# A change to a kernel

A Trainium2 kernel in raw Bass. Each change is traced through the code before it is run; then its result is given, and at the end why.

## The inputs

From the reference program:

~~~python
D_MODEL = 1024
BATCH = 1
SEQ = 512
DEPTH = 2
MLA_HEADS = 8
MLA_NOPE = 64
MLA_ROPE = 32
MLA_V = 64
Q_LORA = 384
KV_LORA = 256
MLA_WIDTH = MLA_HEADS * MLA_V
DIL_PAIRS = ((128, 1), (512, 4), (2048, 16))
DIL_GROUPS = 3
DIL_HEADS = 8
DIL_HD = 64
DIL_WIDTH = DIL_HEADS * DIL_HD
ROT_DIM = DIL_HD // 4
MIX_WIDTH = MLA_WIDTH + DIL_WIDTH
ROPE_THETA = 500000.0
Q_BLOCK = 128
EPS = 1e-6
IN_SPLITS = (Q_LORA, KV_LORA, MLA_ROPE, MLA_WIDTH, 3 * DIL_GROUPS * DIL_WIDTH, DIL_WIDTH)
IN_WIDTH = Q_LORA + KV_LORA + MLA_ROPE + MLA_WIDTH + 3 * DIL_GROUPS * DIL_WIDTH + DIL_WIDTH
GRID_W = 64
CTX_LEN = 256
N_Q_HEADS = 8
N_KV_HEADS = 2
HEAD_DIM = 64
Q_PER_KV = N_Q_HEADS // N_KV_HEADS
ATTN_WIDTH = N_Q_HEADS * HEAD_DIM
KV_WIDTH = N_KV_HEADS * HEAD_DIM
ROPE_THETA_2 = 10000.0
POOL_WINDOWS = (2, 4, 8, 16)
POOL_GROUP = 128
POOL_WIDTH = POOL_GROUP * len(POOL_WINDOWS)
SG_GROUPS = 4
SG_GROUP_WIDTH = 128
SG_CHUNK = 128
SG_WIDTH = SG_GROUPS * SG_GROUP_WIDTH
CONV_K = 3
def setup_inputs(seed=0):
    out = dict(first_inputs(seed))
    for name, value in second_inputs(seed + 1).items():
        if name != "x":
            out[name + "_2"] = value
    return out
def setup_inputs(seed=0):
    import zlib
    import numpy as np
    out = dict(_drawn_inputs(seed))
    spreads = {}
    factors = {'norm_g': 8.0,
     'q_norm_g': 8.0,
     'kv_norm_g': 8.0,
     'ctx_2': 5.451,
     'q_gain_2': 8.0,
     'k_gain_2': 8.0,
     'sg_gain_2': 4.651,
     'router_g_b_2': 20.897,
     'router_e_b_2': 22.484,
     'sg_b_2': 3.356}
    for name, (base, spread) in spreads.items():
        noise = np.random.default_rng([zlib.crc32(name.encode()), seed]).standard_normal(out[name].shape)
        drawn = base * np.exp(spread * noise) if base else spread * noise
        out[name] = __import__('jax').numpy.asarray(drawn.astype(out[name].dtype))
    for name, factor in factors.items():
        out[name] = (out[name] * factor).astype(out[name].dtype)
    return out
~~~

## The kernel

This version passes the check below. Parts that the changes do not touch are left out, as marked.

~~~python
import concourse.bass as bass
import numpy as np
from concourse import mybir
from contextlib import ExitStack
F32 = mybir.dt.float32
BF16 = mybir.dt.bfloat16
I32 = mybir.dt.int32
ALU = mybir.AluOpType
ACT = mybir.ActivationFunctionType
AX = mybir.AxisListType
ds = bass.ds
P = 128
S, D = 512, 1024
NT, KD = S // P, D // P
DEPTH = 2
EPS = 1e-6
Q_LORA, KV_LORA, ROPE_M = 384, 256, 32
# ... lines 18 to 29 left out
MODW = 6 * D
MCH = 256
# ... lines 32 to 42 left out
X_AT, XN_AT, W_AT, ARENA_AT = 0, 4096, 8192, 32768
POOL_WORDS = 46176
def first_block(nc, d, keep, stack, sems):
    ident, prmT, gB, mT, ones, eps = (keep[n] for n in ("ident", "prmT", "gB", "mT", "ones", "eps"))
    psA, psT, psSO = (keep[n] for n in ("psA", "psT", "psSO"))
    psS, psO = psSO[:, 0:3, :].rearrange("p a n -> p (a n)"), psSO[:, 3, :]
    def sb(name, shape, dt=F32):
        return stack.enter_context(nc.sbuf_tensor(name, shape, dt))
    def sem(name):
        return sems.enter_context(nc.semaphore(name))
    pool_mem = keep["pool_mem"]
# ... lines 54 to 69 left out
    mixT = by(at(ARENA_AT + 1120, 4096), KD)
# ... lines 71 to 181 left out
    QK_SLOT = (((1, 0, 1, 2), (2, 0, 2, 2), (1, 0, 1, 3)), ((2, 0, 2, 3), (1, 0, 1, 4), (2, 0, 2, 4)),
               ((1, 0, 1, 5), (1, 2048, 3, 1), (2, 0, 2, 5)), ((1, 0, 1, 6), (1, 2048, 3, 2), (2, 0, 2, 6)))
    engines = {}
# ... lines 185 to 189 left out
    if True:
        @on("sync")
        def _(sp):
            def load(slot, src, n):
                sp.dma_start(ring[slot][:, 0:n], src).then_inc(w_loaded[slot], 16)
            def gate_cols(src):
                sp.dma_start(ring[0][:, 3072:4096], src).then_inc(gw_loaded, 16)
            def queries_keys(L, hp, g):
                slot, at, loaded, _ = QK_SLOT[hp][g]
                sp.dma_start(ring[slot][:, at:at + 2048], d["w_qk"][L, hp, g]).then_inc(w_loaded[loaded], 16)
# ... lines 200 to 293 left out
            sp.dma_start(fg, d["final_g"].partition_broadcast(P)).then_inc(fg_loaded, 16)
# ... lines 295 to 303 left out
            for i, col in enumerate(GATE_COL):
                sp.dma_start(wm_flat[:, D * i:D * i + D], d["macc"][:, col:col + D]).then_inc(gates_loaded, 16)
# ... lines 306 to 311 left out
        def _(pool):
# ... lines 313 to 335 left out
            pairs = MODW // (2 * MCH)
# ... lines 337 to 344 left out
            pool.dma_start(ys, qtab[:].rearrange("p (o h) n -> p o (h n)", o=1).to_broadcast(list(ys.shape))).then_inc(ys_filled, 16)
            pool.wait_ge(ys_filled, 16)
        @on("tensor")
        def _(pe):
# ... lines 349 to 382 left out
            def project_qk(L, hp, g, c):
                slot, at, loaded, count = QK_SLOT[hp][g]
# ... lines 385 to 387 left out
            def project_v(L, hp, t):
                slot, count = (0, 2 + hp) if hp else (2, 1)
                pe.wait_ge(w_loaded[slot], 16 * (LOADS[slot] * L + count))
# ... lines 391 to 432 left out
            def dil_scores(L, hp, t):
# ... lines 434 to 442 left out
                score(1, 1024, 0, slice(0, S)).then_inc(s_ready, 1)
# ... lines 444 to 446 left out
            def dil_values(L, hp, t):
# ... lines 448 to 453 left out
                chunks = []
# ... lines 455 to 586 left out
        def _(act):
# ... lines 588 to 609 left out
            def latent_out(L, c, t):
                col, cols, normed = ((0, 384, Q_LORA), (384, 288, KV_LORA))[c]
# ... lines 612 to 615 left out
                nc.scalar.activation(cTP[:, t, col:col + cols], bank[:, 0:cols], ACT.Copy).then_inc(pa_copied[n % 2], 1)
# ... lines 617 to 709 left out
        def _(dve):
# ... lines 711 to 736 left out
            def hT_half(L, t):
# ... lines 738 to 740 left out
                nc.vector.tensor_tensor(hT[:, 4:KD, tile(t)], psT[:, 1, :].rearrange("p (k n) -> p k n", k=4),
                                        gain.to_broadcast([P, 4, P]), ALU.mult).then_inc(turned_copied[1], 1)
# ... lines 743 to 749 left out
            def rotated(hp, g, c):
# ... lines 751 to 754 left out
                nc.vector.tensor_tensor(out, out, swapped[:], ALU.add).then_inc(qk_roped, 1)
# ... lines 756 to 767 left out
            def gated_out(L, k, gate, n):
                dve.wait_ge(o_ready, 2 * (8 * L + k + 1))
                dve.wait_ge(*copied_of(PA * L + n))
                nc.vector.tensor_tensor(spread(mixT[:, k, :], L), by_tile(psO), by_tile(gate), ALU.mult).then_inc(o_copied, 1)
# ... lines 772 to 774 left out
            def fold_columns():
# ... lines 776 to 778 left out
                for c in range(4):
                    for b in range(4):
                        own, here = slice(32 * b, 32 * b + 32), slice(32 * c, 32 * c + 32)
# ... lines 782 to 807 left out
            for L in range(DEPTH):
# ... lines 809 to 862 left out
                for hp in range(4):
                    for t in range(NT):
                        m = 16 + 4 * hp + t
                        dve.wait_ge(s_ready, 2 * (STEPS * L + m) + 2)
                        for h in range(2):
# ... lines 868 to 871 left out
                            dve.sem_inc(negm_ready, 1)
                        if t == 0 and hp == 0:
                            gated_out(L, 3, gate_a[:, 1, :], PA_MLA[3] + 2)
                        elif t == 0:
                            dve.wait_ge(o_ready, 2 * (8 * L + 4 + hp))
                            nc.vector.tensor_copy(spread(mixT[:, 3 + hp, :], L), by_tile(psO)).then_inc(o_copied, 1)
# ... lines 878 to 903 left out
                def added(t, half):
# ... lines 905 to 907 left out
                    nc.vector.tensor_tensor(piece, piece, psA[:, half, :], ALU.add).then_inc(pa_copied[half], 1)
# ... lines 909 to 950 left out
EXPERTS, EG, D_EXP = 16, 4, 256
EXP_BUFS = 4
TOP = 2
CHUNKS = (TOP * S + EXPERTS * (P - 1)) // P
THR = CHUNKS + 1
def second_block(nc, d, keep, stack, sems):
    ident, prmT, gB, mT, ones, eps = (keep[n] for n in ("ident", "prmT", "gB", "mT", "ones", "eps"))
    psA, psT, psSO = (keep[n] for n in ("psA", "psT", "psSO"))
    psS, psO = psSO[:, 0:2, :], psSO[:, 2:4, :]
    def sb(name, shape, dt=F32):
        return stack.enter_context(nc.sbuf_tensor(name, shape, dt))
    def sem(name):
        return sems.enter_context(nc.semaphore(name))
    pool_mem = keep["pool_mem"]
# ... lines 965 to 969 left out
    mixT = flat_mix.rearrange("p (k n) -> p k n", k=KD)
    flat_aT = pool_mem[:, W_AT + 20480:W_AT + 24576]
    aT = flat_aT.rearrange("p (k n) -> p k n", k=KD)
    arena = pool_mem[:, ARENA_AT:ARENA_AT + 13408]
    def part(at, *shape):
        n = 1
        for s in shape:
            n *= s
        v = arena[:, at:at + n]
        if len(shape) == 2:
            return v.rearrange("p (a b) -> p a b", a=shape[0])
        if len(shape) == 3:
            return v.rearrange("p (a b c) -> p a b c", a=shape[0], b=shape[1])
        return v
# ... lines 984 to 1001 left out
    zc = part(10240, 4, S + 2)
    sgw, sggain = part(12296, 4, P), part(12808, 512)
    xg, xgT, ysb = part(0, 2, D), part(2048, 2, KD, P), part(4096, 2, D)
    ygat = part(0, TOP, NT, D)
    sg, hid, hidT = part(8192, 2, D_EXP), part(8704, 2, D_EXP), part(9216, 2, D_EXP)
    tab_at = 9728
    tri, low16, iota = part(tab_at, P), part(tab_at + P, EXPERTS, EXPERTS), part(tab_at + P + 256, P)
    thr, tokid = part(tab_at + 2 * P + 256, THR), part(tab_at + 2 * P + 256 + THR, TOP * NT)
    cno = part(tab_at + 2 * P + 264 + THR, THR)
# ... lines 1011 to 1017 stand in the diff
    selsum = part(tmp_at + 400 + 16 * THR, NT + 1, EXPERTS)
    nch, incl, excl = part(tmp_at + 272, EXPERTS), part(tmp_at + 288, EXPERTS), part(tmp_at + 304, EXPERTS)
    slot, ge_sum = part(tmp_at + 320, TOP * NT), part(tmp_at + 328, TOP * NT)
# ... lines 1021 to 1035 stand in the diff
    rtw = sb("rtw", [P, DEPTH, KD, EG + EXPERTS])
    rtb = sb("rtb", [P, DEPTH, EG + EXPERTS])
    poolw = sb("poolw", [P, 4, P])
# ... lines 1039 to 1047 left out
    gmax = sb("gmax", [P, NT])
# ... lines 1049 to 1051 left out
    ehot = sb("ehot", [P, 2, NT, EG])
    esel = sb("esel", [P, NT, EG])
# ... lines 1054 to 1057 left out
    idx = sb("idx", [P, CHUNKS + 3], I32)
# ... lines 1059 to 1061 left out
    waited = keep["waited"]
# ... lines 1063 to 1066 left out
    sgw_loaded = sem("sgw_loaded")
    counts_loaded = sem("counts_loaded")
    wo_loaded = [sem(f"wo_loaded{i}") for i in range(2)]
# ... lines 1070 to 1075 left out
    a_ready = sem("a_ready")
# ... lines 1077 to 1091 left out
    r_ready = sem("r_ready")
    r_exp = sem("r_exp")
    r_exps = sem("r_exps")
    mt_loaded = sem("mt_loaded")
    xs_stored = sem("xs_stored")
    sel_ready = sem("sel_ready")
    cnt_ready = sem("cnt_ready")
# ... lines 1099 to 1104 stand in the diff
            return [[sem(f"{name}{l}_{b}") for b in range(n)] for l in range(DEPTH)]
        return [sem(f"{name}{l}") for l in range(DEPTH)]
    exp_loaded = per_layer("exp_loaded", EXP_BUFS)
# ... lines 1108 to 1132 left out
    A_KV, A_CTX, A_POOL, A_PY, A_ODD, A_S = 4, 8, 10, 14, 18, 38
    def chunks(eng):
        return eng.value_load(plan[0:1, CHUNKS + 3:], min_val=EXPERTS, max_val=CHUNKS)
    def rows(ap):
        return ap.rearrange("a p k n -> p (a k) n")
    keep.update(w_q=w_q, w_kv=w_kv, w_p=w_p, cx=cx, mbrow=mbrow)
    engines = {}
# ... lines 1140 to 1156 left out
    def mean_square(act, i, src, junk, done):
        nc.scalar.activation(junk, src, ACT.Square, accum_out=ss2[:, i:i + 1])
        act.drain()
        nc.scalar.activation(rms2[:, i:i + 1], ss2[:, i:i + 1], ACT.Sqrt, scale=1.0 / D, bias=eps[:]).then_inc(done, 1)
# ... lines 1161 to 1188 left out
    keep.update(turn_tile=turn_rows_of, square_tile=square_tile, square_context=square_context, modulated_low=modulated_low,
                modulated_high=modulated_high, norm_residual=norm_residual)
    if True:
        @on("sync")
        def _(sp):
            sp.wait_ge(xf_ready, NT)
            sp.dma_start(rope2[:], d["rope_2"]).then_inc(tab_loaded, 16)
            for i, n in enumerate(("q_gain", "k_gain")):
                sp.dma_start(gains[:, i, :], d[n].partition_broadcast(P)).then_inc(tab_loaded, 16)
            for l in range(DEPTH):
                sp.dma_start(rtw[:, l], d["router_w"][l].rearrange("(k p) n -> p k n", p=P)).then_inc(tab_loaded, 16)
                sp.dma_start(rtb[:, l, :], d["router_b"][l].partition_broadcast(P)).then_inc(tab_loaded, 16)
            sp.dma_start(poolw[:], d["pool_w"].rearrange("g c d -> c g d")).then_inc(tab_loaded, 16)
# ... lines 1202 to 1225 stand in the diff
                    for b in range(EXP_BUFS):
                        c = EXP_BUFS * i + b
# ... lines 1228 to 1236 stand in the diff
            sp.wait_ge(moe_done, 1)
            sp.dma_start(wslot(4096 * ODD_SLOT[0]), w_i[:, :, 0:512]).then_inc(wodd_loaded[ODD_SLOT[0]], 16)
            for t in range(NT):
                sp.wait_ge(yg_loaded[t], 32)
            for c in range(1, 4):
                sp.dma_start(wslot(4096 * ODD_SLOT[c]), w_i[:, :, 512 * c:512 * c + 512]).then_inc(wodd_loaded[ODD_SLOT[c]], 16)
# ... lines 1243 to 1248 stand in the diff
                sp.wait_ge(h_ready, NT + t + 1)
                sp.dma_start(d["out"][t * P:(t + 1) * P, :], h[:, t, :]).then_inc(stored, 16)
            sp.wait_ge(stored, 16 * NT)
        @on("gpsimd")
        def _(pool):
# ... lines 1254 to 1257 left out
            for g, w in enumerate(POOL_W):
# ... lines 1259 to 1269 left out
                nc.gpsimd.tensor_tensor(pbuf[:, g, PAD:PAD + S], sums[:, b, 0:S], pbuf[:, g, PAD:PAD + S],
                                        ALU.subtract).then_inc(pooled, 1)
            def experts(l):
                def gather(c, b):
                    nc.gpsimd.tensor_copy(idx1[:, b:b + 1], idx[:, ds(c, 1)]).then_inc(idx_moved[l], 1)
                    pool.wait_ge(idx_moved[l], c - 1)
# ... lines 1276 to 1287 stand in the diff
                        with pool.If(c + 2 < n):
                            pool.wait_ge(xt_ready[l][1], c + 1)
                            pool.sem_inc(waited, 1)
                            gather(c + 2, b)
                pool.wait_ge(y_stored[l], 16 * n + 16)
                pool.sem_inc(waited, 1)
                for t in range(NT):
                    for i in range(TOP):
# ... lines 1296 to 1304 left out
        def _(pe):
            def turn(n, blocks):
                turn_blocks(pe, n, blocks)
            def fill(n, width, pairs):
                if n >= 2:
                    pe.wait_ge(a_copied, n - 1)
                for i, (lhs, rhs) in enumerate(pairs):
                    m = nc.tensor.matmul(psA[:, n % 2, 0:width], lhs, rhs, start=(i == 0), stop=(i == len(pairs) - 1))
# ... lines 1313 to 1324 stand in the diff
                for t in range(NT):
                    for half, (w, wait) in enumerate(halves):
                        n = 2 * t + half
                        if n >= 2:
                            pe.wait_ge(y2_added, 8 * l + n - 1)
                        for k in range(KD):
                            m = nc.tensor.matmul(psA[:, half, :], mixT[:, k, tile(t)], w[:, k, :],
                                                 start=(k == 0), stop=(k == KD - 1))
                        m.then_inc(y2_ready, 1)
                    if t >= 1:
# ... lines 1335 to 1342 stand in the diff
                pe.wait_ge(sel_ready, l + 1)
                flat_sum = selsum.rearrange("p t e -> p (t e)")
                every = (NT + 1) * EXPERTS
                for s in range(NT + 1):
                    at = s * EXPERTS
# ... lines 1348 to 1356 stand in the diff
                    pe.wait_ge(xg_loaded[l][b], 16 * use)
                    for half in range(2):
                        if not first:
# ... lines 1360 to 1371 left out
                def turn_hidden(c, b):
                    pe.wait_ge(hid_ready[l], c + 1)
                    for k in range(2):
                        m = nc.tensor.transpose(psS[:, b, tile(k)], hid[:, b, tile(k)], ident[:])
                    m.then_inc(ht_ready[l], 1)
                def down(c, b, w):
                    pe.wait_ge(ht_copied[l], c + 1)
                    for half in range(2):
                        pe.wait_ge(yc_copied[l], 2 * c + half + 1)
                        for k in range(2):
                            m = nc.tensor.matmul(psO[:, half, :], hidT[:, b, tile(k)],
# ... lines 1383 to 1390 stand in the diff
                with pe.Fori(0, (CHUNKS + 1) // EXP_BUFS) as i:
                    for w in range(EXP_BUFS):
                        c, b = EXP_BUFS * i + w, w % 2
# ... lines 1394 to 1406 left out
                pe.sem_inc(moe_done, 1)
# ... lines 1408 to 1446 left out
            pe.wait_ge(a_copied, A_PY)
# ... lines 1448 to 1490 left out
            pe.wait_ge(tab_loaded, 16 * 8)
            for g in range(4):
                pe.wait_ge(pooled, g + 1)
# ... lines 1494 to 1501 stand in the diff
                fill(A_ODD + t, 512, [(aT[:, k, tile(t)], wslot(4096 * ODD_SLOT[0])[:, k, :]) for k in range(KD)])
            turn_tile(T_ODD, N_ODD, 0)
# ... lines 1504 to 1510 left out
            pe.wait_ge(sgw_loaded, 32)
# ... lines 1512 to 1514 left out
            for c, slot in enumerate(ODD_SLOT):
                if c == 0:
                    continue
                pe.wait_ge(wodd_loaded[slot], 32 if c == 4 else 16)
# ... lines 1519 to 1527 left out
            for t in range(NT):
# ... lines 1529 to 1532 left out
                m.then_inc(a_ready, 1)
# ... lines 1534 to 1539 left out
            out_product(1, ((wslot(0), lambda: pe.wait_ge(wodd_loaded[0], 32)),
                            (wslot(4096), lambda: pe.wait_ge(wodd_loaded[1], 32))))
            experts(1)
        @on("scalar")
        def _(act):
            def copy_out(n, out, src, func=ACT.Copy, **kw):
                act.wait_ge(a_ready, n + 1)
# ... lines 1547 to 1550 left out
            def experts(l, mul, shift):
# ... lines 1552 to 1572 left out
                act.sem_inc(y_stored[l], 16)
                act.wait_ge(plan_ready, l + 1)
# ... lines 1575 to 1591 left out
            for n in range(NT + CT):
                bank = psA[:, n % 2, :]
                act.wait_ge(a_ready, A_KV + n + 1)
# ... lines 1595 to 1598 left out
            act.sem_inc(n_rms, CT)
# ... lines 1600 to 1627 left out
            def values_out(j):
                act.wait_ge(o2_ready, NT * j + NT)
                nc.scalar.activation(mixT[:, j, :], psO[:, j % 2, :], ACT.Copy).then_inc(o2_copied, 1)
# ... lines 1631 to 1651 left out
            for t in range(NT):
                act.wait_ge(a_ready, A_ODD + 4 + t + 1)
# ... lines 1654 to 1665 left out
            for t in range(NT):
                act.wait_ge(a_ready, A_S + t + 1)
# ... lines 1668 to 1673 left out
        def _(dve):
            def modulated(first, out, width, mul, shift):
                for k in range(KD):
                    dve.wait_ge(t_ready, first + k + 1)
                    nc.vector.tensor_scalar(out[:, k, :], psT[:, (first + k) % 2, 0:width], amul[:, mul, k:k + 1],
                                            mT[:, shift + k:shift + k + 1], ALU.mult, ALU.add).then_inc(t_copied, 1)
# ... lines 1680 to 1682 left out
            def col(x, n=EG):
                return x.rearrange("p (t o) -> p t o", o=1).to_broadcast([P, NT, n])
            def add_output(l, mul, shift, lows):
                for t in range(NT):
                    for half in range(2):
# ... lines 1688 to 1692 left out
                        nc.vector.tensor_tensor(piece, piece, tmp, ALU.add).then_inc(y2_added, 1)
# ... lines 1694 to 1697 left out
            def first_hot(hot):
                nc.vector.tensor_tensor(prio_hot, hot, first4.rearrange("p (o n) -> p o n", o=1).to_broadcast([P, NT, EG]), ALU.mult)
                dve.drain()
                nc.vector.tensor_reduce(left[:], prio_hot, AX.X, ALU.max)
                dve.drain()
                nc.vector.tensor_tensor(hot, prio_hot, col(left[:]), ALU.is_equal)
# ... lines 1704 to 1709 stand in the diff
                dve.drain()
                nc.vector.tensor_reduce(gmax[:], lg[:, :, 0:EG], AX.X, ALU.max)
                dve.drain()
                nc.vector.tensor_tensor(ghot[:], lg[:, :, 0:EG], col(gmax[:]), ALU.is_equal)
                nc.vector.tensor_tensor(gexp[:], lg[:, :, 0:EG], col(gmax[:]), ALU.subtract).then_inc(r_exp, 1)
                dve.drain()
                first_hot(ghot[:])
                e4 = lg[:, :, EG:].rearrange("p t (g e) -> p t g e", g=EG)
                g4 = ghot[:, :, :].rearrange("p t (g o) -> p t g o", o=1).to_broadcast([P, NT, EG, EG])
                nc.vector.tensor_tensor(prod[:], e4, g4, ALU.mult)
# ... lines 1720 to 1746 stand in the diff
                    nc.vector.tensor_tensor(ehot[:, i], ehot[:, i], eexp[:], ALU.mult)
                dve.drain()
                nc.vector.tensor_reduce(wts[:], ehot[:], AX.X, ALU.add)
                dve.drain()
                nc.vector.tensor_tensor(left[:], wts[:, 0, :], wts[:, 1, :], ALU.add)
                dve.drain()
                nc.vector.tensor_tensor(gsum[:], gsum[:], left[:], ALU.mult)
                dve.drain()
                nc.vector.reciprocal(left[:], gsum[:])
                dve.drain()
# ... lines 1757 to 1762 stand in the diff
                out = big[:, 0:EXPERTS * (NT - 1)].rearrange("p (e j) -> p e j", e=EXPERTS)
                nc.vector.tensor_tensor(out, last.rearrange("p (e o) -> p e o", o=1).to_broadcast([P, EXPERTS, NT - 1]),
                                        thr[:, 1:NT].rearrange("p (o j) -> p o j", o=1).to_broadcast([P, EXPERTS, NT - 1]), ALU.is_gt)
                dve.drain()
                nc.vector.tensor_reduce(nch, out, AX.X, ALU.add)
                dve.drain()
                out = big[:, 0:EXPERTS * EXPERTS].rearrange("p (e j) -> p e j", e=EXPERTS)
                nc.vector.tensor_tensor(out, low16, nch.rearrange("p (o j) -> p o j", o=1).to_broadcast([P, EXPERTS, EXPERTS]), ALU.mult)
                dve.drain()
                nc.vector.tensor_reduce(incl, out, AX.X, ALU.add)
                dve.drain()
                out = big[:, 0:THR * EXPERTS].rearrange("p (c e) -> p c e", c=THR)
                nc.vector.tensor_tensor(out, cno.rearrange("p (c o) -> p c o", o=1).to_broadcast([P, THR, EXPERTS]),
                                        incl.rearrange("p (o e) -> p o e", o=1).to_broadcast([P, THR, EXPERTS]), ALU.is_ge)
                nc.vector.tensor_scalar(plan[:, CHUNKS + 3:], incl[:, EXPERTS - 1:EXPERTS], float(EXPERTS), None, ALU.add)
                nc.vector.tensor_tensor(excl, incl, nch, ALU.subtract)
                dve.drain()
                nc.vector.tensor_reduce(past[:, 0, :], out, AX.X, ALU.add)
# ... lines 1781 to 1786 stand in the diff
                dve.drain()
                nc.vector.scalar_tensor_tensor(at_slot, at_slot, float(P), cnt[:, 0:NT, :], ALU.mult, ALU.add)
                dve.drain()
                nc.vector.tensor_tensor(at_slot, at_slot, eno.rearrange("p (o e) -> p o e", o=1).to_broadcast([P, NT, EXPERTS]), ALU.add)
                dve.drain()
                out = big[:, 0:TOP * NT * EXPERTS]
                for i in range(TOP):
                    nc.vector.tensor_tensor(out[:, i * 64:(i + 1) * 64], sel[:, i, :], at_slot.rearrange("p t e -> p (t e)"), ALU.mult)
# ... lines 1795 to 1818 stand in the diff
                    dve.wait_ge(xt_ready[l][1], c + 1)
                    for k in range(4, KD):
                        m = nc.vector.tensor_scalar(xgT[:, b, k, :], psT[:, 1, (k - 4) * P:(k - 3) * P], amul[:, mul, k:k + 1],
                                                    mT[:, shift + k:shift + k + 1], ALU.mult, ALU.add)
# ... lines 1823 to 1826 left out
                def hidden_out(c, b):
                    dve.wait_ge(ht_ready[l], c + 1)
                    nc.vector.tensor_copy(hidT[:, b, :], psS[:, b, 0:D_EXP]).then_inc(ht_copied[l], 1)
# ... lines 1830 to 1835 left out
                dve.sem_inc(yc_copied[l], 2)
# ... lines 1837 to 1865 left out
            for t in range(NT):
                dve.wait_ge(sq_ready, t + 1)
                nc.vector.tensor_reduce(ssh[:, 10 * t:10 * t + 10], heads(sq[:, t % 2, :], 10), AX.X, ALU.add).then_inc(sq_used, 1)
            dve.wait_ge(sq_ready, 5)
            nc.vector.tensor_reduce(ssh[:, 40:44], heads(sq[:, 0, 0:CT * P], 4), AX.X, ALU.add).then_inc(sq_used, 1)
# ... lines 1871 to 1901 left out
            dve.sem_inc(qk_ready, 1)
# ... lines 1903 to 1908 left out
            def maximum(u):
# ... lines 1910 to 1916 left out
                dve.sem_inc(negm2_ready, 1)
# ... lines 1918 to 1955 left out
            dve.wait_ge(sgw_loaded, 32)
# ... lines 1957 to 1964 left out
            dve.wait_ge(a_copied, A_ODD + 20)
# ... lines 1966 to 1978 left out
            for g in range(4):
                nc.vector.tensor_tensor(mixT[:, 4 + g, :], hx[:, g, :], bg[:, g, :], ALU.mult).then_inc(yd_ready, 1)
# ... lines 1981 to 1990 left out
def layouts(inputs):
# ... lines 1992 to 1998 left out
    def tables(positions, dim, theta):
        c, s = rope(positions, dim, theta)
        both = np.stack([np.concatenate([c, c], -1), np.concatenate([-s, s], -1)])
# ... lines 2002 to 2012 left out
    out = {
# ... lines 2014 to 2019 left out
        "rope_2": axial, "pool_counts": (np.float32(1.0) / counts.astype(np.float32)),
        "final_g": f["final_g"],
        "mod_b_gates": f["mod_b_2"].reshape(2, 6, 1024)[:, [2, 5]].reshape(1, 4, 1024),
        "mod_w": f["mod_w_2"],
    }
    rows128, thr = np.arange(128), 24
    both = lambda a: np.broadcast_to(a, (128, a.shape[-1]))
    out["moe_tab"] = np.concatenate([
        rows128[:, None] < rows128[None, :],
# ... lines 2029 to 2035 stand in the diff
        out[n] = f[n + "_2"][0]
    paired = np.arange(512).reshape(2, 4, 64).transpose(1, 0, 2).reshape(-1)
    out["even_w_in"] = np.concatenate([out["even_w_in"][:, paired], out["even_w_in"][:, 512:]], 1)
    out["even_w_out"] = np.concatenate([out["even_w_out"][paired], out["even_w_out"][512:]], 0)
    for n in ("q_gain", "k_gain", "sg_gain"):
        out[n] = f[n + "_2"].reshape(-1)
    gate_up = np.concatenate([f["w_gate_2"], f["w_up_2"]], -1)
    out["w_gu"] = gate_up.reshape(2, 16, 8, 128, 512).transpose(0, 1, 3, 2, 4)
# ... lines 2044 to 2072 left out
def program(nc, d, out):
# ... lines 2074 to 2078 left out
    with ExitStack() as both:
        def sb(name, shape):
            return both.enter_context(nc.sbuf_tensor(name, shape, F32))
# ... lines 2082 to 2086 left out
            "pool_mem": sb("pool_mem", [P, POOL_WORDS]),
# ... lines 2088 to 2096 left out
        for name in ("waited", "xf_ready", "gates_loaded", "mb_loaded", "folded", "mod_ready", "gb_ready", "gb_copied", "cx_loaded",
                     "c_rms"):
            keep[name] = both.enter_context(nc.semaphore(name))
        keep["wi_loaded"] = [both.enter_context(nc.semaphore(f"wi_loaded{i}")) for i in range(3)]
# ... lines 2101 to 2137 left out
~~~

## The check

Each version is built for the chip and then run in the instruction-level simulator with its race detector on. The run must end, and the outputs must be finite and agree with the reference within bounds. A version can fail by a data race, a semaphore race, a deadlock, NaN or inf, wrong values, a read of memory that it has not written, or a refusal by the build. The simulator fills memory that was never written with NaN and refuses most reads of bytes that still belong to an earlier tile.

## Change 1, to the kernel above

~~~diff
--- before.py
+++ after.py
@@ -1011,7 +1011,9 @@
     at = tab_at + 2 * P + 264 + 2 * THR
     own, further, eno = part(at, THR), part(at + THR, EXPERTS), part(at + THR + EXPERTS, EXPERTS)
     first4 = part(at + THR + 2 * EXPERTS, EG)
-    TABW = 2 * P + 264 + 3 * THR + 2 * EXPERTS + EG
+    earlier = part(at + THR + 2 * EXPERTS + EG, EG, EG)
+    ranked = part(at + THR + 2 * EXPERTS + EG + EG * EG, TOP, EG)
+    TABW = 2 * P + 264 + 3 * THR + 2 * EXPERTS + EG + EG * EG + TOP * EG
     tmp_at = tab_at + TABW
     sel = part(tmp_at, TOP, NT * EXPERTS)
     cnt = part(tmp_at + 192, NT + 1, EXPERTS)
@@ -1021,15 +1023,20 @@
     at_slot = part(tmp_at + 336, NT, EXPERTS)
     prio_hot = part(tmp_at + 320, NT, EG)
     past, chunk_hot = part(tmp_at + 400, TOP * NT, THR), part(tmp_at + 400 + 8 * THR, TOP * NT, CHUNKS)
-    assert tmp_at + 400 + 16 * THR + (NT + 1) * EXPERTS <= 13408
+    tok_hot = part(tmp_at + 480 + 16 * THR, TOP * NT, EXPERTS)
+    at_rank = tmp_at + 608 + 16 * THR
+    ahead, beats, beaten = part(at_rank, NT, EG * EG), part(at_rank + 64, NT, EG), part(at_rank + 80, NT, EG)
+    first2, where = part(at_rank + 96, NT, EG), part(at_rank + 112, TOP * NT)
+    here = part(at_rank + 120, TOP * NT, EXPERTS)
+    assert at_rank + 248 <= 12296
     slot_hot = part(2048, TOP * NT, P)
-    big = part(0, 1024)
+    big = part(4096, 1024)
     w_q, w_kv, w_p = (wreg[:, a:a + KD * n].rearrange("p (k n) -> p k n", k=KD) for a, n in ((0, 512), (4096, 256), (8192, 512)))
     gate_sums = wreg[:, 12288:16384]
     def wslot(at, n=512, k=KD):
         return wreg[:, at:at + k * n].rearrange("p (k n) -> p k n", k=k)
-    gu_w = [wslot(0), wslot(6144), mixT[:, :, :], aT[:, :, :]]
-    down_w = [wslot(at, D, 2) for at in (4096, 10240, 12288, 14336)]
+    gu_w = [wslot(8192), wslot(0), mixT[:, :, :], aT[:, :, :]]
+    down_w = [wslot(at, D, 2) for at in (12288, 4096, 6144, 14336)]
     rope2 = sb("rope2", [P, 2, NT, HD])
     gains = sb("gains", [P, 2, HD])
     amul = keep["amul"]
@@ -1099,6 +1106,9 @@
     hot_ready = sem("hot_ready")
     idx_ready = sem("idx_ready")
     plan_ready = sem("plan_ready")
+    pos_ready = sem("pos_ready")
+    own_ready = sem("own_ready")
+    more_ready = sem("more_ready")
     moe_done = sem("moe_done")
     def per_layer(name, n=0):
         if n:
@@ -1202,24 +1212,30 @@
             w_o = d["even_w_out"].rearrange("(k p) n -> p k n", p=P)
             sp.wait_ge(t_ready, T_CTX)
             sp.dma_start(counts, d["pool_counts"].partition_broadcast(P)).then_inc(counts_loaded, 16)
+            sp.wait_ge(a_ready, A_PY)
+            sp.dma_start(wslot(0), w_o[:, :, 0:512]).then_inc(wo_loaded[0], 16)
             sp.wait_ge(gb_ready, 2 * NT)
-            sp.dma_start(wslot(12288), w_o[:, :, 0:512]).then_inc(wo_loaded[0], 16)
-            sp.wait_ge(a_ready, A_PY)
-            sp.dma_start(wslot(0), w_o[:, :, 512:1024]).then_inc(wo_loaded[1], 16)
+            sp.dma_start(wslot(4096), w_o[:, :, 512:1024]).then_inc(wo_loaded[1], 16)
             def load_expert(l, e, b, used=None):
                 if used is not None:
                     sp.wait_ge(yc_half[l][1], used)
                 sp.dma_start(gu_w[b], rows(d["w_gu"][l][e])).then_inc(exp_loaded[l][b], 16)
                 sp.dma_start(down_w[b], rows(d["w_dn"][l][e])).then_inc(exp_loaded[l][b], 16)
             def load_experts(l, norm):
-                sp.dma_start(part(tab_at, TABW), d["moe_tab"]).then_inc(mt_loaded, 16)
-                for b in range(3):
-                    load_expert(l, slice(b, b + 1), b)
-                for t in range(NT):
+                def store_rows(t):
                     sp.wait_ge(n_xn, norm + t + 1)
                     sp.dma_start(d["xs"][t * P:(t + 1) * P, :], xm[:, t, :]).then_inc(xs_stored, 16)
+                sp.dma_start(part(tab_at, TABW), d["moe_tab"]).then_inc(mt_loaded, 16)
+                for t in range(NT - 1):
+                    store_rows(t)
+                load_expert(l, slice(1, 2), 1)
+                store_rows(NT - 1)
+                load_expert(l, slice(2, 3), 2)
                 sp.wait_ge(r_ready, NT * (l + 1))
                 load_expert(l, slice(3, 4), 3)
+                if l == 0:
+                    sp.dma_start(sgw, d["sg_w"].rearrange("g p q -> p g q")).then_inc(sgw_loaded, 16)
+                    sp.dma_start(sggain, d["sg_gain"].partition_broadcast(P)).then_inc(sgw_loaded, 16)
                 sp.wait_ge(plan_ready, l + 1)
                 n = chunks(sp)
                 with sp.Fori(0, (CHUNKS - 1) // EXP_BUFS) as i:
@@ -1228,9 +1244,8 @@
                         with sp.If(c + EXP_BUFS < n):
                             e = sp.value_load(plan[0:1, ds(c + EXP_BUFS, 1)], min_val=0, max_val=EXPERTS - 1)
                             load_expert(l, ds(e, 1), b, c + 1)
+            load_expert(0, slice(0, 1), 0)
             sp.wait_ge(y2_ready, 8)
-            sp.dma_start(sgw, d["sg_w"].rearrange("g p q -> p g q")).then_inc(sgw_loaded, 16)
-            sp.dma_start(sggain, d["sg_gain"].partition_broadcast(P)).then_inc(sgw_loaded, 16)
             w_i = d["odd_w_in"].rearrange("(k p) n -> p k n", p=P)
             w_o = d["odd_w_out"].rearrange("(k p) n -> p k n", p=P)
             load_experts(0, N_MOE[0])
@@ -1243,6 +1258,8 @@
             for i, (slot, chunk) in enumerate(((3, w_i[:, :, 2048:2560]), (0, w_o[:, :, 0:512]), (1, w_o[:, :, 512:1024]))):
                 sp.wait_ge(a_ready, A_ODD + 4 * i + 4)
                 sp.dma_start(wslot(4096 * slot), chunk).then_inc(wodd_loaded[slot], 16)
+            sp.wait_ge(a_ready, A_ODD + 20)
+            load_expert(1, slice(0, 1), 0)
             sp.wait_ge(y2_ready, 16)
             load_experts(1, N_MOE[1])
             for t in range(NT):
@@ -1276,12 +1293,14 @@
                     pool.sem_inc(waited, 1)
                     pool.indirect_dma_start(xg[:, b, :], None, d["xs"], bass.IndirectOffsetOnAxis(idx1[:, b:b + 1], 0))\
                         .then_inc(xg_loaded[l][b], 16)
-                pool.wait_ge(plan_ready, l + 1)
                 pool.wait_ge(xs_stored, 16 * NT * (l + 1))
-                n = chunks(pool)
+                pool.wait_ge(own_ready, l + 1)
                 for b in range(2):
                     pool.indirect_dma_start(xg[:, b, :], None, d["xs"], bass.IndirectOffsetOnAxis(idx[:, b:b + 1], 0))\
                         .then_inc(xg_loaded[l][b], 16)
+                pool.wait_ge(plan_ready, l + 1)
+                n = chunks(pool)
+                pool.wait_ge(more_ready, l + 1)
                 with pool.Fori(0, (CHUNKS + 1) // 2) as i:
                     for b in range(2):
                         c = 2 * i + b
@@ -1313,12 +1332,13 @@
                 m.then_inc(a_ready, 1)
             def turn_tile(first, norm, t):
                 turn_rows_of(pe, first, norm, t)
-            def route(l, t):
+            def route(l, t, ks=range(KD)):
                 pe.wait_ge(t_copied, T_N2[l] + 2 * t + 2)
-                for k in range(KD):
+                for k in ks:
                     m = nc.tensor.matmul(psO[:, 0, t * 20:t * 20 + 20], aT[:, k, tile(t)], rtw[:, l, k, :],
                                          start=(k == 0), stop=(k == KD - 1))
-                m.then_inc(r_ready, 1)
+                if k == KD - 1:
+                    m.then_inc(r_ready, 1)
             def out_product(l, halves):
                 for w, wait in halves:
                     wait()
@@ -1335,8 +1355,9 @@
                         turn_tile(T_N2[l], N_MOE[l], t - 1)
                     if t >= 2:
                         route(l, t - 2)
+                route(l, 2, range(0, KD // 2))
                 turn_tile(T_N2[l], N_MOE[l], 3)
-                route(l, 2)
+                route(l, 2, range(KD // 2, KD))
                 route(l, 3)
             def experts(l):
                 pe.wait_ge(mt_loaded, 16 * (l + 1))
@@ -1348,9 +1369,17 @@
                     m = nc.tensor.matmul(psO[:, 1, at:every], ones[:] if s else tri, flat_sum[:, 0:every - at],
                                          start=(s == 0), stop=(s == NT))
                 m.then_inc(cnt_ready, 1)
+                for s in range(TOP * NT):
+                    if s % NT == 0:
+                        pe.wait_ge(pos_ready, TOP * l + s // NT + 1)
+                    m = nc.tensor.matmul(psS[:, 0, 0:EXPERTS], slot_hot[:, s, :], tok_hot[:, s, :],
+                                         start=(s == 0), stop=(s == TOP * NT - 1))
+                m.then_inc(idx_ready, 1)
+                pe.wait_ge(plan_ready, l + 1)
+                n = chunks(pe)
                 pe.wait_ge(hot_ready, l + 1)
                 for s in range(TOP * NT):
-                    m = nc.tensor.matmul(psS[:, 0, 0:CHUNKS], slot_hot[:, s, :], chunk_hot[:, s, :],
+                    m = nc.tensor.matmul(psS[:, 1, 0:CHUNKS - EXPERTS], slot_hot[:, s, :], chunk_hot[:, s, EXPERTS:],
                                          start=(s == 0), stop=(s == TOP * NT - 1))
                 m.then_inc(idx_ready, 1)
                 def turn_rows(c, b, use, first=False):
@@ -1383,8 +1412,6 @@
                                                  down_w[w][:, k, half * 512:half * 512 + 512],
                                                  start=(k == 0), stop=(k == 1))
                         m.then_inc(yc_half[l][half], 1)
-                pe.wait_ge(plan_ready, l + 1)
-                n = chunks(pe)
                 turn_rows(0, 0, 1, first=True)
                 turn_rows(1, 1, 1)
                 gate_up(0, 0, 0, 1)
@@ -1494,8 +1521,8 @@
                 fill(A_PY + g, S, [(poolw[:, g, :], pbuf[:, g, PAD:PAD + S])])
             pe.wait_ge(o2_copied, 4)
             pe.wait_ge(a_copied, A_ODD)
-            out_product(0, ((wslot(12288), lambda: pe.wait_ge(wo_loaded[0], 16)),
-                            (wslot(0), lambda: pe.wait_ge(wo_loaded[1], 16))))
+            out_product(0, ((wslot(0), lambda: pe.wait_ge(wo_loaded[0], 16)),
+                            (wslot(4096), lambda: pe.wait_ge(wo_loaded[1], 16))))
             experts(0)
             def project_u(t):
                 pe.wait_ge(t_copied, T_ODD + 2 * t + 2)
@@ -1704,6 +1731,7 @@
                 dve.drain()
             def route(l):
                 dve.wait_ge(mt_loaded, 16 * l + 16)
+                nc.vector.memset(selsum[:, NT, :], 0.0)
                 dve.wait_ge(r_ready, NT * (l + 1))
                 nc.vector.tensor_tensor(lg[:], psO[:, 0, 0:80].rearrange("p (t n) -> p t n", t=NT),
                                         rtb[:, l, :].rearrange("p (o n) -> p o n", o=1).to_broadcast([P, NT, 20]), ALU.add)
@@ -1720,27 +1748,40 @@
                 dve.drain()
                 nc.vector.tensor_reduce(esel[:], prod[:, :, :, :].rearrange("p t g e -> p t e g"), AX.X, ALU.add)
                 dve.drain()
+                pairs = ahead.rearrange("p t (a b) -> p t a b", a=EG)
+                nc.vector.tensor_tensor(pairs, esel[:].rearrange("p t (o b) -> p t o b", o=1).to_broadcast([P, NT, EG, EG]),
+                                        esel[:].rearrange("p t (a o) -> p t a o", o=1).to_broadcast([P, NT, EG, EG]), ALU.is_ge)
                 nc.vector.tensor_reduce(gmax[:], esel[:], AX.X, ALU.max)
                 dve.drain()
-                nc.vector.tensor_tensor(ehot[:, 0], esel[:], col(gmax[:]), ALU.is_equal)
+                nc.vector.tensor_tensor(ahead, ahead, earlier.rearrange("p (o a) b -> p o (a b)", o=1).to_broadcast([P, NT, EG * EG]), ALU.mult)
                 nc.vector.tensor_tensor(eexp[:], esel[:], col(gmax[:]), ALU.subtract).then_inc(r_exp, 1)
                 dve.drain()
-                first_hot(ehot[:, 0])
-                nc.vector.scalar_tensor_tensor(esel[:], ehot[:, 0], -3e38, esel[:], ALU.mult, ALU.add)
-                dve.drain()
-                nc.vector.tensor_reduce(gmax[:], esel[:], AX.X, ALU.max)
-                dve.drain()
-                nc.vector.tensor_tensor(ehot[:, 1], esel[:], col(gmax[:]), ALU.is_equal)
-                dve.drain()
-                first_hot(ehot[:, 1])
+                nc.vector.tensor_reduce(beaten, pairs, AX.X, ALU.add)
+                nc.vector.tensor_reduce(beats, ahead.rearrange("p t (a b) -> p t b a", a=EG), AX.X, ALU.add)
+                dve.drain()
+                nc.vector.tensor_tensor(beats, beaten, beats, ALU.subtract)
+                dve.drain()
+                def at_rank(i):
+                    return ranked[:, i, :].rearrange("p (o e) -> p o e", o=1).to_broadcast([P, NT, EG])
+                nc.vector.tensor_tensor(first2, at_rank(1), beats, ALU.is_ge)
+                for i in range(TOP):
+                    nc.vector.tensor_tensor(ehot[:, i], at_rank(i), beats, ALU.is_equal)
+                dve.drain()
+                flat_sum = selsum[:, 0:NT].rearrange("p t e -> p (t e)")
+                nc.vector.tensor_tensor(flat_sum.rearrange("p (t g e) -> p t g e", t=NT, g=EG),
+                                        first2.rearrange("p t (o e) -> p t o e", o=1).to_broadcast([P, NT, EG, EG]),
+                                        g4, ALU.mult).then_inc(sel_ready, 1)
                 for i in range(TOP):
                     nc.vector.tensor_tensor(sel[:, i, :].rearrange("p (t g e) -> p t g e", t=NT, g=EG),
                                             ehot[:, i].rearrange("p t (o e) -> p t o e", o=1).to_broadcast([P, NT, EG, EG]),
                                             g4, ALU.mult)
                 dve.drain()
-                flat_sum = selsum[:, 0:NT].rearrange("p t e -> p (t e)")
-                nc.vector.memset(selsum[:, NT, :], 0.0)
-                nc.vector.tensor_tensor(flat_sum, sel[:, 0, :], sel[:, 1, :], ALU.add).then_inc(sel_ready, 1)
+                def each(x, n):
+                    return x.rearrange("p (s o) -> p s o", o=1).to_broadcast([P, x.shape[-1], n])
+                def along(x, m, n):
+                    return x.rearrange("p (o n) -> p o n", o=1).to_broadcast([P, m, n])
+                by_slot = sel.rearrange("p i (t e) -> p (i t) e", e=EXPERTS)
+                nc.vector.tensor_tensor(tok_hot, by_slot, each(tokid, EXPERTS), ALU.mult)
                 dve.wait_ge(r_exps, 2 * l + 2)
                 nc.vector.tensor_reduce(gsum[:], gexp[:], AX.X, ALU.add)
                 for i in range(TOP):
@@ -1757,6 +1798,16 @@
                 nc.vector.tensor_tensor(wts[:], wts[:], left[:].rearrange("p (o t) -> p o t", o=1).to_broadcast([P, TOP, NT]),
                                         ALU.mult)
                 dve.wait_ge(cnt_ready, l + 1)
+                for i in range(TOP):
+                    nc.vector.tensor_tensor(here[:, NT * i:NT * i + NT, :].rearrange("p t e -> p (t e)"), sel[:, i, :],
+                                            psO[:, 1, 0:NT * EXPERTS], ALU.mult)
+                dve.drain()
+                nc.vector.tensor_reduce(where, here, AX.X, ALU.add)
+                dve.drain()
+                for i in range(TOP):
+                    own_slots = slice(NT * i, NT * i + NT)
+                    nc.vector.scalar_tensor_tensor(slot_hot[:, own_slots, :], along(iota, NT, P), float(P), each(where[:, own_slots], P),
+                                                   ALU.add, ALU.is_equal).then_inc(pos_ready, 1)
                 nc.vector.tensor_copy(cnt.rearrange("p t e -> p (t e)"), psO[:, 1, 0:(NT + 1) * EXPERTS])
                 dve.drain()
                 last = cnt[:, NT, :]
@@ -1781,6 +1832,12 @@
                 nc.vector.tensor_tensor(excl, excl, further, ALU.add)
                 dve.drain()
                 nc.vector.tensor_tensor(plan[:, 0:THR], past[:, 0, :], own, ALU.add)
+                dve.drain()
+                dve.sem_inc(plan_ready, 1)
+                dve.wait_ge(idx_ready, 2 * l + 1)
+                nc.vector.tensor_copy(idx[:, 0:EXPERTS], psS[:, 0, 0:EXPERTS])
+                dve.drain()
+                dve.sem_inc(own_ready, 1)
                 nc.vector.scalar_tensor_tensor(at_slot, cnt[:, 0:NT, :], float(P),
                                                excl.rearrange("p (o e) -> p o e", o=1).to_broadcast([P, NT, EXPERTS]),
                                                ALU.is_ge, ALU.mult)
@@ -1795,24 +1852,21 @@
                 dve.drain()
                 nc.vector.tensor_reduce(slot, out.rearrange("p (s e) -> p s e", e=EXPERTS), AX.X, ALU.add)
                 dve.drain()
-                def each(x, n):
-                    return x.rearrange("p (s o) -> p s o", o=1).to_broadcast([P, TOP * NT, n])
-                def along(x, n):
-                    return x.rearrange("p (o n) -> p o n", o=1).to_broadcast([P, TOP * NT, n])
-                nc.vector.tensor_tensor(past, each(slot, THR), along(thr, THR), ALU.is_ge)
+                nc.vector.tensor_tensor(past, each(slot, THR), along(thr, TOP * NT, THR), ALU.is_ge)
                 nc.vector.tensor_copy(slots[:], slot)
                 dve.drain()
                 nc.vector.tensor_reduce(ge_sum, past, AX.X, ALU.add)
-                nc.vector.tensor_tensor(chunk_hot, past[:, :, 0:CHUNKS], past[:, :, 1:], ALU.subtract)
-                dve.drain()
-                nc.vector.tensor_tensor(chunk_hot, chunk_hot, each(tokid, CHUNKS), ALU.mult)
+                over = slice(EXPERTS, CHUNKS)
+                nc.vector.tensor_tensor(chunk_hot[:, :, over], past[:, :, over], past[:, :, EXPERTS + 1:THR], ALU.subtract)
+                dve.drain()
+                nc.vector.tensor_tensor(chunk_hot[:, :, over], chunk_hot[:, :, over], each(tokid, CHUNKS - EXPERTS), ALU.mult)
                 nc.vector.scalar_tensor_tensor(slot, ge_sum, -float(P), slot, ALU.mult, ALU.add)
                 dve.drain()
-                nc.vector.tensor_tensor(slot_hot, along(iota, P), each(slot, P), ALU.is_equal).then_inc(hot_ready, 1)
-                dve.wait_ge(idx_ready, l + 1)
-                nc.vector.tensor_copy(idx[:, 0:CHUNKS], psS[:, 0, 0:CHUNKS])
-                dve.drain()
-                dve.sem_inc(plan_ready, 1)
+                nc.vector.tensor_tensor(slot_hot, along(iota, TOP * NT, P), each(slot, P), ALU.is_equal).then_inc(hot_ready, 1)
+                dve.wait_ge(idx_ready, 2 * l + 2)
+                nc.vector.tensor_copy(idx[:, EXPERTS:CHUNKS], psS[:, 1, 0:CHUNKS - EXPERTS])
+                dve.drain()
+                dve.sem_inc(more_ready, 1)
             def experts(l, mul, shift):
                 route(l)
                 def rows_out(c, b):
@@ -2029,7 +2083,8 @@
         both(np.tri(16).reshape(1, 256)), both(rows128[None] - 128), both(128 * np.arange(thr)[None]),
         np.tile(rows128[:, None] + 128 * np.arange(4)[None], (1, 2)), both(np.arange(thr)[None] - 16),
         both(np.where(np.arange(thr) < 16, np.arange(thr), 0)[None]), both(15 - np.arange(16)[None]),
-        both(128 * np.arange(16)[None]), both(np.arange(4, 0, -1)[None])], -1).astype(np.float32)
+        both(128 * np.arange(16)[None]), both(np.arange(4, 0, -1)[None]), both(np.tri(4, 4, -1).reshape(1, 16)),
+        both((np.arange(2)[:, None] - 3 + np.arange(4)[None]).reshape(1, 8))], -1).astype(np.float32)
     out["router_w"] = np.concatenate([f["router_g_w_2"], f["router_e_w_2"]], -1)
     out["router_b"] = np.concatenate([f["router_g_b_2"], f["router_e_b_2"]], -1)
     for n in ("ctx", "even_w_in", "even_w_out", "odd_w_in", "odd_w_out", "pool_w", "sg_w"):
~~~

### Trace

1. The hunks in order.
 - Layout: tables `earlier` and `ranked`; `TABW` grows; new `tok_hot`, `ahead`, `beats`, `beaten`, `first2`, `where`, `here`; `big` moves from arena 0 to 4096; expert slots of `gu_w`/`down_w` are permuted.
 - Semaphores `pos_ready`, `own_ready`, `more_ready`.
 - SP: `wo` goes to `wslot(0)` and `wslot(4096)`; expert 0 is loaded early in both layers; row stores are interleaved with expert loads; `sgw` loads move.
 - Pool: the first two gathers wait on `own_ready`; later ones on `more_ready`.
 - PE: `route(l, 2)` splits in two; two index matmul groups, psS bank 0 then bank 1; `chunks(pe)` moves earlier; `out_product` slots change.
 - DVE: ranking replaces the second max search; early `sel_ready`; `where` and `slot_hot` from counts; `plan_ready` comes early.
 - Host table: two more column blocks.

2. Space. CHUNKS = 3056 // 128 = 23, THR = 24. Old TABW = 256+264+72+32+4 = 628; new 652. `first4` is at 10352..10356, `earlier` 10356..10372, `ranked` 10372..10380, `tmp_at` = 10380. In offsets from `tmp_at`: `past` 400..592, `chunk_hot` 592..776, `selsum` 784..864, `tok_hot` 864..992, then `at_rank` = 11372 and `here` ends at 11620, below 12296 where `sgw` starts. No two live buffers overlap, apart from `prio_hot` over `slot`/`ge_sum`, whose last use is `first_hot(ghot[:])` before either is written. The host appends 16 and 8 columns after `np.arange(4, 0, -1)`, in the same order.

3. Does the ranking give the right top two, given that `pairs` is a view of `ahead` that is masked in place before `beaten` is reduced? `pairs[a,b]` = s[b] >= s[a], and `earlier[a,b]` is 1 for b < a. After masking, `beaten[e]` = #{b<e: s[b]>=s[e]} and `beats[e]` = #{a>e: s[e]>=s[a]}. True rank with ties to the lower index is beaten + (3-e) - beats. So beaten - beats = rank - 3 + e. The table holds i - 3 + e, so `is_equal` means rank i and `is_ge` with i=1 means rank at most 1. The masking in place is what the formula needs. Each write-read pair has a `dve.drain()` between. Ties go the way `first4` (4,3,2,1) sends them. `r_exp` still gets two increments per layer, and `eexp` still uses the first maximum.

4. Is the name `at_rank` a problem, an integer outside and a function inside `route`? The function is local to DVE `route`, defined before its uses, and the integer is not used there. `each` and `along` now stand before their first use; `each` takes its count from `x.shape[-1]`, 8 for `tokid` and 4 for `where[:, own_slots]`.

5. Counts. `flat_sum` is `first2` times `g4`, the union of both choices, then increments `sel_ready`. The zero row `selsum[:, NT, :]` is set earlier on the same engine, with many drains between, so PE's `flat_sum[:, 0:every - at]` reads written bytes. In layer 1 the memset follows `mt_loaded` 32, whose DMA is issued after `y2_ready` 16, so the odd layer's `zc` over those bytes is finished.

6. First index group. `here` = `sel` times `psO[:, 1, 0:64]` has one PSUM input, legal by the Trainium skill's PSUM page. `where` is the zero-based place in the expert. `iota` holds -128..-1, so `iota + 128 == where` marks rows 0..127 and drops places 128 and up. PE multiplies `slot_hot[:, s]` by `tok_hot[:, s]`: column e of psS bank 0 is the first chunk of expert e, matching the plan in which chunks 0..15 are the experts themselves. PE waits for `pos_ready` 1 at s=0 and 2 at s=4 in layer 0, 3 and 4 in layer 1; DVE increments once per i. `tok_hot` was written on DVE earlier, with drains between.

7. Second group. Can DVE overwrite `slot_hot` while PE reads it? The second write comes after `dve.wait_ge(idx_ready, 2 * l + 1)`, which PE's last matmul of group one increments. `chunk_hot[:, s, EXPERTS:]` is 7 wide, as are `past[..., 17:24]`, psS bank 1 columns and `idx[:, 16:23]`. All shapes agree.

8. Deadlock. DVE: `pos_ready`, then `plan_ready`, wait idx 1, `own_ready`, `hot_ready`, wait idx 2, `more_ready`. PE: cnt, wait pos, idx 1, wait plan, wait hot, idx 2. Pool: own, plan, more. No wait precedes its producer. `plan` is complete and drained at the early increment and is not rewritten in the layer. `slots` is written after `plan_ready`, but Pool passes `more_ready`, later than that write on DVE, before reading it. The ACT lines after its own `plan_ready` wait are left out.

9. PSUM banks. DVE reads psO bank 1 while PE writes psS bank 0: different banks; later DVE reads psS bank 0, and PE writes psS bank 1 only after `hot_ready`, which DVE increments after that read. `turn_hidden` into psS needs gated rows, which need DVE's `rows_out` copies, after DVE's two index copies in order.

10. Early gathers write `xg` at arena 0..2048. Old `big` lived there; now it is at 4096..5120, inside `ysb`, which is filled only from chunk outputs. `slot_hot` at 2048..3072 shares `xgT`, written only after PE's `xt_ready`, and those transposes follow both index groups; the tensor-engine page says matmuls finish in program order. Pool reads `idx[:, 0:2]` after `own_ready`, while DVE writes columns 16..22: disjoint.

11. Weight slots. Expert 0: 8192..14336; expert 1: 0..6144; expert 2: `mixT` and 6144..8192; expert 3: `aT` and 14336..16384. Disjoint. Layer 0's expert 0 lands after `a_ready` 14 (q, kv, context and pool fills done) and `gb_ready` 8, the gate on `gate_sums` that the old write to 12288 had. `wo` in 0..8192 passes the same waits. Who else uses 6144..8192 is not printed. Experts 1 and 2 load after `y2_ready` 8, so both `wo` halves and `mixT` are read.

12. Layer 1's expert 0 overwrites odd slots 2 and part of 3. `a_ready` A_ODD+20 = 38 means all five chunks of four fills are done; `out_product(1)` uses only slots 0 and 1. Expert loads 1 and 2 follow `y2_ready` 16.

13. Split `route(l, 2)`. The first half opens the group at k=0 in psO bank 0 and only `turn_tile` runs between, into psT. By the PSUM page another `first_mm` in that bank would clear its bits; there is none until `route(l, 3)`, after k=7. `r_ready` rises only at k=7, four per layer. The first half waits for `t_copied` of tile 2, already turned in the loop; its copies need nothing from tile 3's transposes.

14. Moved loads. `sgw` is still loaded after `y2_ready` 8 and in layer 0 only, so `sgw_loaded` reaches 32 once. The row stores total four per layer, matching `16 * NT * (l + 1)`.

15. No fault was found. The riskiest access is the reuse of `slot_hot` by two groups, closed by `dve.wait_ge(idx_ready, 2 * l + 1)`; the early expert-0 load is next, closed by `a_ready` 14 and 38. What remains is in unprinted lines: the tenant of 6144..8192 and the semaphore total after three more. The forecast is a pass.

Verdict before the run: it passes the check (chance of passing: 86 in 100).

### Result

The version passed the check. It also gave the right result on a Trainium2 chip.

## Why change 1 passed

A near version failed with a data race:

~~~text
RaceCondition: Single-core race (core 0)
READ(pool_mem) without proper synchronization with prior op WRITE(pool_mem) that updates exp_loaded0_0 to 32, but this READ only waited on exp_loaded0_0 >= 0. The prior op is SDMA packets on HWDGE queue of SP (qSPDynamicHW) engines 0,1,2,3,4,5,6,7,8,9,10,11,12,13,14,15 (#119 on engine 0).
Prior Instruction I-240 :  SP DMACopy out=[dt.float32@pool_mem_set+20480:[[46176, 128], [1, 2048]]] in=[dt.float32@in_w_dn_set:[[2048, 128], [1, 2048]]] queue=qSPDynamicHW mode=Copy oob_is_err=True cce_op=AluOpType.bypass single_packet=False ant_dge_precooked=True  update:S[exp_loaded0_0]+=16
[cut]
~~~

From that version to this one:

~~~diff
--- before.py
+++ after.py
@@ -1522,6 +1522,6 @@
             pe.wait_ge(o2_copied, 4)
             pe.wait_ge(a_copied, A_ODD)
-            out_product(0, ((wslot(12288), lambda: pe.wait_ge(wo_loaded[0], 16)),
-                            (wslot(0), lambda: pe.wait_ge(wo_loaded[1], 16))))
+            out_product(0, ((wslot(0), lambda: pe.wait_ge(wo_loaded[0], 16)),
+                            (wslot(4096), lambda: pe.wait_ge(wo_loaded[1], 16))))
             experts(0)
             def project_u(t):
@@ -1807,6 +1807,6 @@
                 for i in range(TOP):
                     own_slots = slice(NT * i, NT * i + NT)
-                    nc.vector.tensor_tensor(slot_hot[:, own_slots, :], along(iota, NT, P), each(where[:, own_slots], P),
-                                            ALU.is_equal).then_inc(pos_ready, 1)
+                    nc.vector.scalar_tensor_tensor(slot_hot[:, own_slots, :], along(iota, NT, P), float(P), each(where[:, own_slots], P),
+                                                   ALU.add, ALU.is_equal).then_inc(pos_ready, 1)
                 nc.vector.tensor_copy(cnt.rearrange("p t e -> p (t e)"), psO[:, 1, 0:(NT + 1) * EXPERTS])
                 dve.drain()
~~~

The easiest place to break is the new early `load_expert(0, slice(0, 1), 0)`. SP issues it after the two `wo` loads and before `sp.wait_ge(y2_ready, 8)`, so nothing holds it until `out_product(0)` has finished. In the kernel before the change, expert 0 was loaded only inside `load_experts`, after that wait.

It is safe beside `out_product(0)` because expert 0 takes words 8192 to 14336 of the weight area (`wslot(8192)` and `wslot(12288, D, 2)`), while `out_product(0, ((wslot(0), ...` with `wslot(4096)` reads only 0 to 8192, where SP now puts `wo`.

The near version kept `wslot(12288)` and `wslot(0)` in that call. Its message names a write at `pool_mem_set+20480`, 2048 words from `in_w_dn_set`. `W_AT` 8192 plus 12288 is 20480, so this is expert 0's down weight, the write that brings `exp_loaded0_0` to 32. The read waited for `exp_loaded0_0 >= 0`. The printed part of the message does not name the reader. Of the lines that differ, only the `out_product(0)` call touches those words, so the read is one of its matmuls; the `wo_loaded` waits there do not cover that DMA. The other differing line, the write of `slot_hot`, works in the arena from 32768 up and mends a separate fault of values: `iota` holds -128..-1 and without the added 128 never equals a place.

The rule comes from the code and the message: a read of bytes that a DMA writes is kept clear of that DMA by a wait for its semaphore, or by a different address, or by a DMA that is issued only after the read has finished, as the old wait on `y2_ready` ensured.

The trace in hindsight. The forecast was right. Step 11 decided it with the slot ranges, though it never quoted the changed `out_product` call; it took the `wo` range 0..8192 as what PE reads. Step 15 ranked `slot_hot` above this place, and its "closed by `a_ready` 14 and 38" is incomplete: in layer 0, `gb_ready` guards `gate_sums`, and only the slot ranges keep the load clear of `out_product(0)`, which runs after `a_ready` 14.

Step 11 is false in "`wo` in 0..8192 passes the same waits": the first half, `wslot(0)`, is issued after `a_ready` 14 and before `sp.wait_ge(gb_ready, 2 * NT)`. Only `wslot(4096)` and expert 0 pass both. This is harmless to `gate_sums`, which starts at 12288.

The arithmetic in steps 2, 3, 6, 7 and 12 recounts correctly. Step 8 left ACT's lines open, and steps 11 and 15 left open the tenant of 6144..8192 and the semaphore total. The pass and the right result on the chip show no failure from these.

To carry over. When a weight load is moved ahead of the wait that followed an earlier consumer, add up the slot addresses that consumer still reads and compare them with the moved load's whole range. When buffers are permuted, check that the reader's slot arguments moved together with the loader's.
